# A change to a kernel

A Trainium2 kernel in raw Bass. Each change is traced through the code before it is run; then its result is given, and at the end why.

## The inputs

From the reference program:

~~~python
D_MODEL = 1024
BATCH = 1
SEQ = 128
DEPTH = 2
DEC_BATCH = 1
DEC_SEQ = 256
PAST_LEN = 128
GRID_W = 64
HEAD_DIM = 64
N_Q_HEADS = 8
N_KV_HEADS = 2
GROUP = N_Q_HEADS // N_KV_HEADS
ATT_W = N_Q_HEADS * HEAD_DIM
KV_W = N_KV_HEADS * HEAD_DIM
N_FREQ = HEAD_DIM // 4
ROPE_THETA = 10000.0
CONV_W = 512
POOL_W = 512
POOL_SIZES = (2, 4, 8, 16)
POOL_GROUPS = 4
POOL_GC = POOL_W // POOL_GROUPS
N_BRANCH = 4
BRANCH_W = 512
D_FF = -(-(8 * D_MODEL) // (3 * 256)) * 256
BLOCK = 128
WINDOW = 128
EPS = 1e-6
NEG = -1e30
kernel_name = "hybrid_diffusion_prefix_trunk_step"
_drawn_inputs = setup_inputs
def setup_inputs(seed: int = 0) -> dict:
    key = jax.random.key(seed)
    ks = jax.random.split(key, 32)
    n = lambda k, s, sc: jax.random.normal(k, s, jnp.float32) * sc
    n_in = 2 * ATT_W + 4 * KV_W + 3 * CONV_W + POOL_W + N_BRANCH * D_MODEL
    cshape = (DEC_BATCH, DEPTH, PAST_LEN, N_KV_HEADS, HEAD_DIM)
    return {
        'x_prompt': n(ks[0], (BATCH, SEQ, D_MODEL), 1.0),
        'x_sample': n(ks[1], (DEC_BATCH, DEC_SEQ, D_MODEL), 1.0),
        'cache_k_attn': n(ks[2], cshape, 1.0),
        'cache_v_attn': n(ks[3], cshape, 1.0),
        'cache_k_win': n(ks[4], cshape, 1.0),
        'cache_v_win': n(ks[5], cshape, 1.0),
        'c': n(ks[6], (DEC_BATCH, D_MODEL), 1.0),
        'c_ctx': n(ks[7], (D_MODEL,), 1.0),
        'w_mod': n(ks[8], (DEPTH, D_MODEL, 6 * D_MODEL), 0.5 * D_MODEL ** -0.5),
        'b_mod': n(ks[9], (DEPTH, 6 * D_MODEL), 0.01),
        'g_mix': 1.0 + n(ks[10], (DEPTH, D_MODEL), 0.02),
        'g_ffn': 1.0 + n(ks[11], (DEPTH, D_MODEL), 0.02),
        'w_in': n(ks[12], (DEPTH, D_MODEL, n_in), D_MODEL ** -0.5),
        'gq_attn': 1.0 + n(ks[13], (DEPTH, HEAD_DIM), 0.02),
        'gk_attn': 1.0 + n(ks[14], (DEPTH, HEAD_DIM), 0.02),
        'gq_win': 1.0 + n(ks[15], (DEPTH, HEAD_DIM), 0.02),
        'gk_win': 1.0 + n(ks[16], (DEPTH, HEAD_DIM), 0.02),
        'sink_win': n(ks[17], (DEPTH, N_Q_HEADS), 0.5),
        'conv_w': n(ks[18], (DEPTH, 3, CONV_W), 3 ** -0.5),
        'pool_w': n(ks[19], (DEPTH, POOL_GROUPS, POOL_GC, POOL_GC), POOL_GC ** -0.5),
        'pool_scale': 1.0 + n(ks[20], (DEPTH, POOL_W), 0.1),
        'w_branch': n(ks[21], (DEPTH, N_BRANCH, BRANCH_W, D_MODEL), BRANCH_W ** -0.5),
        'w_out': n(ks[22], (DEPTH, D_MODEL, D_MODEL), D_MODEL ** -0.5),
        'w_gate_up': n(ks[23], (DEPTH, D_MODEL, 2 * D_FF), D_MODEL ** -0.5),
        'w_down': n(ks[24], (DEPTH, D_FF, D_MODEL), D_FF ** -0.5),
    }
def setup_inputs(seed=0):
    import zlib
    import numpy as np
    out = dict(_drawn_inputs(seed))
    spreads = {}
    factors = {'cache_k_attn': 6.536,
     'cache_v_attn': 5.238,
     'cache_k_win': 5.266,
     'cache_v_win': 4.307,
     'b_mod': 3.164,
     'g_mix': 2.835,
     'g_ffn': 7.342,
     'gq_attn': 8.0,
     'gk_attn': 2.848,
     'gq_win': 8.0,
     'gk_win': 2.725,
     'sink_win': 8.0,
     'pool_scale': 2.87}
    for name, (base, spread) in spreads.items():
        noise = np.random.default_rng([zlib.crc32(name.encode()), seed]).standard_normal(out[name].shape)
        drawn = base * np.exp(spread * noise) if base else spread * noise
        out[name] = __import__('jax').numpy.asarray(drawn.astype(out[name].dtype))
    for name, factor in factors.items():
        out[name] = (out[name] * factor).astype(out[name].dtype)
    return out
~~~

## The kernel

This version passes the check below. Parts that the changes do not touch are left out, as marked.

~~~python
from contextlib import ExitStack
import numpy as np
import concourse.bass as bass
import concourse.mybir as mybir
P = 128
F32 = mybir.dt.float32
F32R = mybir.dt.float32r
ALU = mybir.AluOpType
ACT = mybir.ActivationFunctionType
AXX = mybir.AxisListType.X
DEPTH = 2
D = 1024
DC = D // P
T_LAT, T_CTX = 256, 128
T = T_LAT + T_CTX
TT = T // P
PAST = 128
HD = 64
NQ, NKV = 8, 2
# ... lines 20 to 26 left out
D_FF = -(-(8 * D) // (3 * 256)) * 256
FC = D_FF // P
EPS = 1e-6
NEG = -1e30
SCALE = HD ** -0.5
# ... lines 32 to 36 left out
LOOKAHEAD = 3
RING = 4
SLAB = 2048
LAT, CTX = slice(0, T_LAT), slice(T_LAT, T)
V_BMOD, V_GMIX, V_GFFN, V_CONV, V_PSC, V_GAIN = 0, 48, 56, 64, 76, 80
# ... lines 42 to 45 left out
K_HEAD, K_SEL, K_MEAN, K_EDGE = 1024, 1026, 1028, 1029
# ... lines 47 to 76 left out
def plan():
    units, slab_of = [], []
    def add(kind, indices, K, slab):
# ... lines 80 to 86 stand in the diff
        for s in range(2):
            add("norm", (2 + 4 * m + 2 * s, 3 + 4 * m + 2 * s), DC, ("pair", c0 + P * s))
    for s in range(2):
        for kind, c0 in (("u", C_U), ("gb", C_GB), ("gc", C_GC), ("pv", C_PV)):
            add(kind, (2 * s, 2 * s + 1), DC, ("in", c0 + 2 * P * s))
    for b, branch in enumerate((1, 3, 0, 2)):
# ... lines 93 to 99 stand in the diff
        add("a", (2 * s, 2 * s + 1), DC, ("gu", 2 * P * s))
        add("b", (2 * s, 2 * s + 1), DC, ("gu", D_FF + 2 * P * s))
    for s in range(4):
        k0 = 0
        for q, K in enumerate((6, 6, 5, 5)):
# ... lines 105 to 108 left out
    base = {}
    for n, u in enumerate(units):
        base.setdefault(u["kind"], n)
    U = len(units)
    hooks = [[] for _ in range(U)]
# ... lines 114 to 123 left out
    P0, G0 = base["u"], base["gate"]
# ... lines 125 to 144 left out
    done = k = 0
    for n in n_attn:
        done += units[n]["K"]
        while k < len(steps) and (k + 0.5) * weight / len(steps) <= done:
# ... lines 149 to 186 stand in the diff
N_F, N_D = BASE["a"], BASE["down"]
assert U % RING == 0 and S % RING == 0
class Signal:
    def __init__(self, sem, per_layer, before=0, step=1):
        self.sem, self.per_layer, self.before, self.step = sem, per_layer, before, step
    def __call__(self, l, k):
        return self.sem, (l * self.per_layer + (k + self.before + 1)) * self.step
class Steps:
    def __init__(self, sem, sizes, name):
        self.sem, self.sizes, self.name = sem, sizes, name
# ... lines 197 to 205 left out
        what, n, offset = self.marks.pop()
# ... lines 207 to 209 left out
def program(nc, io, sizes):
    with ExitStack() as ctx:
        base = (nc.sbuf_base + 63) // 64 * 64
        top = base
        def place(name, shape, dt=F32, at=None):
            nonlocal top
            size = 4 * int(np.prod(shape[1:]))
            size = (size + 31) // 32 * 32
            if at is None:
                at, top = top, top + size
            place.end = at + size
            return nc.alloc_sbuf_tensor_at(name, shape, dt, offset=at)
        raw = place("raw", [P, RING, SLAB])
# ... lines 223 to 227 left out
        G = top
# ... lines 229 to 232 left out
        Z = G + 2 * 16 * T * 4
# ... lines 234 to 257 left out
        nx = place("nx", [P, 4, T], at=Z)
        nf = place("nf", [P, 4, T], at=place.end)
# ... lines 260 to 285 stand in the diff
        exponent = place("exponent", [P, 1])
        assert top <= nc.sbuf_usable_end, (top, nc.sbuf_usable_end)
# ... lines 288 to 294 left out
        bank = psum("bank", [P, RING, 512])
        sc = psum("sc", [P, 2, 512])
        tr = psum("tr", [P, 2, 512])
# ... lines 298 to 303 stand in the diff
        q_stat = signal("q_stat", 10)
        q_bcast = signal("q_bcast", 10)
        v_turned = signal("v_turned", 2)
        k_turned = signal("k_turned", 2)
        past_turned = signal("past_turned", 2)
# ... lines 309 to 316 stand in the diff
        h_full = signal("h_full", 16)
        h_hi_ready = signal("h_hi_ready", 16)
# ... lines 319 to 321 left out
        past_ready = signal("past_ready", 2)
        exps = signal("exps", 24)
# ... lines 324 to 330 stand in the diff
        pool_hi = signal("pool_hi", 4)
        gate_ready = signal("gate_ready", 32)
# ... lines 333 to 337 left out
        lo_ready = signal("lo_ready", U, before=8)
# ... lines 339 to 345 left out
        v_ready = signal("v_ready", 2)
# ... lines 347 to 353 stand in the diff
        pool_ready = signal("pool_ready", 4)
        pool_split = signal("pool_split", 4)
        merge_done = signal("merge_done", 32)
# ... lines 357 to 359 left out
        ff_split = signal("ff_split", FC)
# ... lines 361 to 365 left out
        x_summed = signal("x_summed", 16, before=8)
# ... lines 367 to 369 left out
        vectors_in = signal("vectors_in", 0, step=16)
        tok_in = signal("tok_in", 0, step=16)
        past_in = signal("past_in", 1, step=16 * 2)
        vals_in = signal("vals_in", 1, step=16 * 2)
        pw_in = signal("pw_in", 1, step=16)
# ... lines 375 to 398 stand in the diff
            if u["shape"] == "pair":
# ... lines 400 to 418 stand in the diff
                def columns(w, c0, n=256, K=DC, r0=0):
                    to = dst[:, 0:K * n].rearrange("p (k c) -> p k c", k=K)
# ... lines 421 to 434 stand in the diff
                    to = dst.rearrange("p (k c) -> p k c", k=DC)
                    c = c0 if per else slice(c0, c0 + 256)
                    load(to[:, 0:4, :], w[:, 0:4, c])
                    load(to[:, 4:8, :], w[:, 4:8, c])
                elif what[0] == "pair":
                    w = io["w_in"][l].rearrange("(k p) c -> p k c", p=P)
                    to = dst.rearrange("p (k g c) -> p k g c", k=DC, g=2)
# ... lines 442 to 450 stand in the diff
                        load(to[:, 2:4, :], w[:, 2:4, c])
# ... lines 452 to 463 left out
                else:
                    _, s4, k0, K = what
                    columns(io["w_down"][l], 256 * s4, K=K, r0=k0)
# ... lines 467 to 472 stand in the diff
            stores = UNITS[N_P + 4]["slab"]
            with sp.Fori(0, DEPTH) as l:
                for s in range(0, a0):
                    if s == stores:
                        for m, name in enumerate(("attn", "win")):
                            sp.wait_ge(*k_out_ready(l, m))
                            sp.dma_start(io["k_" + name][0, l].rearrange("t h c -> t (h c)"), k_out[:, m, :]).then_inc(kv_stored.sem, 16)
# ... lines 480 to 499 left out
        def _(pe):
# ... lines 501 to 534 left out
            def three_units(l, n, chunk_ready):
                for m in range(n, n + 3):
                    pe.wait_ge(*lo_ready(l, m))
                for k in range(DC):
                    pe.wait_ge(*chunk_ready(k))
                    for m in range(n, n + 3):
                        ins = product(out_bank(m), parts(m, k), right_operand(m, k, 0), k == 0, k == DC - 1)
                        if k == DC - 1:
                            ins.then_inc(unit_done.sem, 1)
            def statistics(l, which):
                pe.wait_ge(*x_summed(l, -1 if which == 0 else 7))
                for t in range(TT):
                    ins = pe.matmul(tr[:, 0, t:t + 1], x_acc[:, P * t:P * t + P], const[:, K_MEAN:K_MEAN + 1],
                                    start=True, stop=True)
                ins.then_inc(x_stat.sem, 1)
            def broadcast(l, which):
                pe.wait_ge(*x_rs_ready(l, which))
                for t in range(TT):
# ... lines 553 to 596 stand in the diff
                    pe.matmul(tr[:, 1, 0:T_LAT], const[:, K_PERM:K_PERM + P], q_raw[:, i % 3, LAT], start=True, stop=True)
                    for t in range(TT):
                        ins = pe.matmul(tr[:, 1, T_LAT + 2 * t:T_LAT + 2 * t + 2], q_sq[:, i % 2, P * t:P * t + P],
                                        const[:, K_HEAD:K_HEAD + 2], start=True, stop=True)
                    ins.then_inc(q_stat.sem, 1)
                    reader[1] = q_mixed(l, i)
                elif what == "rnorm":
                    pe.wait_ge(*q_rs_ready(l, i))
                    claim(0)
                    for t in range(TT):
                        for g in range(2):
                            c = 2 * t + g
                            ins = pe.matmul(tr[64 * g:64 * g + 64, 0, P * t:P * t + P],
# ... lines 610 to 650 left out
                elif what == "attn":
# ... lines 652 to 658 left out
                    for b, v in enumerate(tiles):
                        for g in range(2):
                            ins = pe.matmul(tr[64 * g:64 * g + 64, 0, 384:512], vals[:, m, v, 64 * g:64 * g + 64],
                                            prob_t[:, i % 2, g, b, :], start=b == 0, stop=v == tiles[-1])
                    ins.then_inc(attn_out.sem, 1)
                elif what == "pool":
# ... lines 665 to 667 left out
                    for to, at in ((LAT, 16), (CTX, 32 + T_LAT)):
                        ins = pe.matmul(bank[:, n % RING, to], pw[:, i, :], pin[:, i % 2, at:at + to.stop - to.start],
# ... lines 670 to 677 stand in the diff
            pe.wait_ge(*tok_in(0, TT - 1))
            for k in range(DC):
                if k >= RING:
                    pe.wait_ge(*x_ready(0, k - RING - 8))
# ... lines 682 to 688 stand in the diff
                pe.transpose(tr[:, 0, P * l:P * l + NV], vec_raw[:, l, :], const[0:NV, K_ID:K_ID + NV]).then_inc(turned.sem, 1)
                pe.wait_ge(*evicted(0, 2 * l))
                pe.matmul(tr[:, 0, 256 + 4 * l:256 + 4 * l + 4], const[:, K_PERM:K_PERM + P],
# ... lines 692 to 707 stand in the diff
                for n in range(3, N_AC):
# ... lines 709 to 728 left out
                unit(l, N_F + 3)
# ... lines 730 to 739 stand in the diff
                if k >= RING:
                    pe.wait_ge(*evicted(0, 2 * DEPTH + (k - RING)))
                for c in range(4):
                    ins = pe.transpose(bank[:, k % RING, P * c:P * c + P],
                                       x[:, 4 * (k % 2) + c, P * (k // 2):P * (k // 2) + P], ident)
                ins.then_inc(turned.sem, 1)
        @block.scalar
        def _(act):
# ... lines 748 to 754 left out
            def post(l, n, it=0, per=0):
# ... lines 756 to 796 left out
                elif kind == "a":
                    act.activation(ff_t[:, i % 2, :], ps, ACT.Tanh, scale=0.5).then_inc(ff_tanh.sem, 1)
            def square(l, k):
                act.wait_ge(*x_ready(l, k))
# ... lines 801 to 812 stand in the diff
                elif what == "cache":
                    act.wait_ge(*past_turned(l, i))
                    act.copy(keys[:, i, 0:PAST], tr[:, 1, 0:P]).then_inc(past_ready.sem, 1)
                elif what == "scores":
                    act.wait_ge(*max_ready(l, i))
                    if i >= 2:
                        act.wait_ge(*probs_turned(l, i - 2))
                    nk = PAST + T_LAT if i % 3 < 2 else T_CTX
                    for g in range(2):
                        ins = act.activation(prob[:, i % 2, g, 0:nk], sc[:, g, 0:nk], ACT.Exp, scale=SCALE,
                                             bias=s_nm[i % 2][:, g:g + 1], accum_out=s_sum[i % 2][:, g:g + 1])
                    ins.then_inc(exps.sem, 1)
                    if i >= 12:
                        act.activation(s_se, s_sd, ACT.Exp).then_inc(sink_exp.sem, 1)
                elif what == "probsT":
                    act.wait_ge(*probs_turned(l, i))
                    if i >= 2:
                        act.wait_ge(*attn_out(l, i - 2))
                    nb = 3 if i % 3 < 2 else 1
                    act.copy(prob_t[:, i % 2, :, 0:nb, :], tr[:, :, 0:P * nb].rearrange("p g (b q) -> p g b q", b=nb))\
                        .then_inc(probs_t_ready.sem, 1)
                elif what == "attn":
                    m, c, t = i // 12, i % 12 // 3, i % 3
                    act.wait_ge(*attn_out(l, i))
                    act.copy(br_hi[:, 8 + 4 * m + c, P * t:P * t + P], tr[:, 0, 384:512]).then_inc(attn_hi.sem, 1)
                elif what == "conv":
                    act.wait_ge(*conv_ready(l, i))
                    act.copy(br_hi[:, i, LAT], cy[:, i % 2, 0:T_LAT])
                    act.copy(br_hi[:, i, CTX], cy[:, i % 2, T_LAT + 1:T + 1]).then_inc(conv_hi.sem, 1)
                elif what == "poolsplit":
                    act.wait_ge(*pooled(l, i))
                    n = BASE["pv"] + 8 * (i // 2) + i % 2
                    act.activation(br_hi[:, 4 + i, :], bank[:, n % RING, 0:T], ACT.Identity,
                                   scale=vec[:, V_PSC + i:V_PSC + i + 1]).then_inc(pool_hi.sem, 1)
            def norm(l, which):
# ... lines 848 to 852 left out
                for d in range(DC):
                    act.wait_ge(*x_normed(l, 8 * which + d))
                    if d >= 4:
                        act.wait_ge(*h_ready(l, 8 * which + d - 4))
                    for c, part in enumerate((LAT, CTX)):
                        ins = act.activation(nf[:, d % 4, part], nx[:, d % 4, part], ACT.Identity,
                                             scale=gain[:, which, d, c:c + 1], bias=modc[:, shift + d, c:c + 1])
                    ins.then_inc(h_full.sem, 1)
                    if d:
# ... lines 862 to 877 stand in the diff
            for k in range(DC):
                act.wait_ge(*x_ready(0, k - 8))
# ... lines 880 to 888 stand in the diff
                for n in range(0, N_AC):
                    slot(l, n)
                with act.Fori(0, 2) as it:
# ... lines 892 to 899 stand in the diff
                norm(l, 1)
# ... lines 901 to 908 left out
        def _(dve):
# ... lines 910 to 957 left out
            def after_split(l, n, it, per):
# ... lines 959 to 987 left out
                elif kind == "pv":
# ... lines 989 to 1005 left out
                    for at, m in ((16, T_LAT), (32 + T_LAT, T_CTX)):
                        ins = dve.scalar_tensor_tensor(p[:, at:at + m], src[:, at:at + m], 1.0 / w, p[:, at:at + m],
                                                       ALU.mult, ALU.subtract)
                    ins.then_inc(pool_ready.sem, 1)
                elif kind == "proj" and i >= 8:
                    d = i % 8
# ... lines 1012 to 1027 stand in the diff
                    own, other = vec[:, gi:gi + 1], vec[:, gi + 4:gi + 5]
                    dve.wait_ge(*q_stat(l, i))
                    if i >= 2:
                        dve.wait_ge(*q_rs_ready(l, i - 2))
                    dve.tensor_scalar(q_ms[i % 2], tr[:, 1, T_LAT:T_LAT + 6], EPS, None, ALU.add).then_inc(q_ms_ready.sem, 1)
# ... lines 1033 to 1096 left out
                elif what == "poolsplit":
                    n = BASE["pv"] + 8 * (i // 2) + i % 2
                    dve.wait_ge(*pool_hi(l, i))
                    lo_part(br_lo[:, 4 + i, :], bank[:, n % RING, 0:T], br_hi[:, 4 + i, :],
                            vec[:, V_PSC + i:V_PSC + i + 1]).then_inc(pool_split.sem, 1)
            def mean_square(l, which):
                dve.wait_ge(*x_stat(l, which))
# ... lines 1104 to 1110 stand in the diff
                def low(d):
                    dve.wait_ge(*h_hi_ready(l, 8 * which + d))
                    lo_part(h_lo[:, d, :], nf[:, d % 4, :], h_hi[:, d, :]).then_inc(h_ready.sem, 1)
                dve.wait_ge(*x_bcast(l, which))
                for d in range(DC):
                    if d >= 4:
                        dve.wait_ge(*h_full(l, 8 * which + d - 4))
                    dve.tensor_tensor(nx[:, d % 4, :], x[:, d, :], tr[:, 0, 0:T], ALU.mult).then_inc(x_normed.sem, 1)
                    if d >= 2:
                        low(d - 2)
# ... lines 1121 to 1132 stand in the diff
            dve.wait_ge(*cond_tanh(0, 1))
            s = chain.made(dve.scalar_tensor_tensor(cond_t[:, 0, :], cond_t[:, 0, :], 1.0, cond_t[:, 1, :], ALU.add, ALU.mult))
# ... lines 1135 to 1138 left out
            for k in range(DC):
                dve.wait_ge(*turned(0, 1 + k))
                dve.tensor_copy(x[:, k, :], bank[:, k % RING, 0:T]).then_inc(x_ready.sem, 1)
            for l in range(DEPTH):
                dve.wait_ge(*turned(0, 1 + DC + 2 * l))
                dve.tensor_copy(vec_all[:, l, 0:NV], tr[:, 0, P * l:P * l + NV]).then_inc(evicted.sem, 1)
# ... lines 1145 to 1151 stand in the diff
                dve.wait_ge(*vec_ready(l, 0))
                s = chain.made(dve.tensor_scalar(nsink[:, :], sink[:, bass.ds(l, 1), :].rearrange("p a v -> p (a v)"),
# ... lines 1154 to 1161 stand in the diff
                for n in range(0, N_AC):
                    slot(l, n)
# ... lines 1164 to 1190 left out
        def _(pool):
            chain = Steps(pool_step, sizes, "pool")
            def add_square(l, k):
# ... lines 1194 to 1196 left out
                if k % 8 == 1:
                    pool.tensor_tensor(x_acc[:, :], x_sq[:, 0, :], x_sq[:, 1, :], ALU.add).then_inc(x_summed.sem, 2)
                    return
                pool.wait_ge(*x_summed(l, k - 1))
                pool.tensor_tensor(x_acc[:, :], x_acc[:, :], x_sq[:, k % 2, :], ALU.add).then_inc(x_summed.sem, 1)
# ... lines 1202 to 1207 stand in the diff
            with pool.Fori(0, DEPTH) as l:
                rms(l, 0)
# ... lines 1210 to 1230 left out
SHAPES_OUT = {
# ... lines 1232 to 1237 left out
    io = {n: nc.dram_tensor(f"in_{n}", s, F32, kind="ExternalInput").ap() for n, s in shapes.items()}
# ... lines 1239 to 1254 left out
~~~

## The check

Each version is built for the chip and then run in the instruction-level simulator with its race detector on. The run must end, and the outputs must be finite and agree with the reference within bounds. A version can fail by a data race, a semaphore race, a deadlock, NaN or inf, wrong values, a read of memory that it has not written, or a refusal by the build. The simulator fills memory that was never written with NaN and refuses most reads of bytes that still belong to an earlier tile. The race detector takes semaphore waits and drains, with what follows from them, as order. Queue order serves between TensorE's matmuls and transposes, except in the row-tile case below; on another engine it does not order a compute instruction's write after an earlier compute instruction's read, whatever the distance. It also counts as data races, when nothing orders them, two engines on one PSUM bank and 32-partition quadrant, reads included; two matmuls from different row tiles of one tiling mode into one bank and quadrant; and two Pool instructions in which different Q7 cores both read or both write the same 16 partitions, the cores being counted from each operand's start partition. A wait on an engine's compute instruction covers its earlier compute instructions. Most reads of SBUF or PSUM bytes last written under another tensor's name are refused, padding included.

## Change 1, to the kernel above

~~~diff
--- before.py
+++ after.py
@@ -80,7 +80,7 @@
         slab_of.append(slab)
         for j, i in enumerate(indices):
             units.append(dict(kind=kind[j] if isinstance(kind, tuple) else kind, i=i, K=K,
-                              part=j, slab_no=len(slab_of) - 1, shape=slab[0]))
+                              part=j, slab=len(slab_of) - 1, shape=slab[0]))
     for m, c0 in enumerate((C_KVA, C_KVC)):
         add(("norm", "v"), (m, m), DC, ("in", c0))
     for m, c0 in enumerate((C_QA, C_QC)):
@@ -93,7 +93,8 @@
         for half in range(2):
             for s in (2 * half, 2 * half + 1):
                 add("gate", (8 * b + 2 * s, 8 * b + 2 * s + 1), DC, ("in", C_GL + branch * D + 2 * P * s))
-            add("proj", [8 * b + 4 * half + d for d in range(4)], 4, ("heads" if b > 1 else "branch", branch, half))
+            for d in (4 * half, 4 * half + 2):
+                add("proj", (8 * b + d, 8 * b + d + 1), 4, ("heads" if b > 1 else "branch", branch, P * d))
     for s in range(4):
         add("out", (2 * s, 2 * s + 1), DC, ("out", s))
     for s in range(FC // 2):
@@ -149,38 +150,21 @@
             hooks[n].extend(steps[k])
             k += 1
     assert k == len(steps)
-    p = 16
-    for n in range(P0, G0):
-        hooks[n].append(("mod", p))
-        hooks[n + 1].insert(0, ("sel", p))
-        p += 1
-    for b in range(4):
-        for x in (2, 4, 9, 12):
-            hooks[G0 + 16 * b + x].append(("mod", p))
-            hooks[G0 + 16 * b + x + 1].insert(0, ("sel", p))
-            p += 1
-    assert p == 48
-    slabs = [("mod", m) for m in range(8)]
-    where, taken = {}, 0
-    def upto(n):
-        nonlocal taken
-        while taken <= units[min(n, U - 1)]["slab_no"]:
-            where[taken] = len(slabs)
-            slabs.append(("w", taken))
-            taken += 1
-    for n in range(U):
-        upto(n + LOOKAHEAD)
-        for what, i in hooks[n]:
-            if what == "mod" and i % 2 == 0:
-                slabs.append(("mod", i // 2))
-    for u in units:
-        u["slab"] = where[u["slab_no"]]
+    AC = G0 + 32
+    for x, at in enumerate((3, 5, 8, 10, 12, 14)):
+        hooks[AC + at - 2].insert(0, ("load", x))
+        hooks[AC + at].append(("mod", x))
+        hooks[AC + at + 1].insert(0, ("sel", x))
+    F = base["a"] + 4
+    hooks[F] += [("load", 12), ("load_next", 0)]
+    hooks[F + 3] += [("mod", 12), ("mod_next", 0), ("load_next", 1)]
+    hooks[F + 5] += [("sel", 12), ("sel_next", 0), ("mod_next", 1)]
+    hooks[F + 7] += [("sel_next", 1)]
     last_unit = {}
     for n, u in enumerate(units):
-        last_unit[u["slab_no"]] = n
-    mod_slab = {i: s for s, (kind, i) in enumerate(slabs) if kind == "mod"}
-    return units, slab_of, slabs, hooks, base, last_unit, mod_slab
-UNITS, SLAB_OF, SLABS, HOOKS, BASE, LAST_UNIT, MOD_SLAB = plan()
+        last_unit[u["slab"]] = n
+    return units, slab_of, hooks, base, last_unit
+UNITS, SLABS, HOOKS, BASE, LAST_UNIT = plan()
 U, S = len(UNITS), len(SLABS)
 N_Q, N_P, N_G = 0, BASE["u"], BASE["gate"]
 N_AC, N_O = N_G + 32, BASE["out"]
@@ -260,26 +244,31 @@
         tok = place("tok", [P, TT, D], at=G)
         vec_raw = place("vec_raw", [NV, DEPTH, P], at=G + TT * D * 4)
         c_raw = place("c_raw", [2 * DC, P], at=place.end)
+        start_w = place("start_w", [P, 4, SLAB], at=place.end)
+        assert place.end <= Z
+        q_at = top
         q = place("q", [P, 8, T])
-        x_sq = place("x_sq", [P, 2, T], at=top - 8 * T * 4)
+        x_sq = place("x_sq", [P, 2, T], at=q_at)
         x_acc = place("x_acc", [P, T], at=place.end)
         keys = place("keys", [P, 2, PAST + T])
         vals = place("vals", [P, 2, 1 + TT, KVW])
         A0 = top
         prob = place("prob", [P, 2, 2, PAST + T_LAT])
         prob_t = place("prob_t", [P, 2, 2, 3, P])
-        ff_t = place("ff_t", [P, 2, T], at=A0)
+        mod_w = place("mod_w", [P, 2, SLAB], at=q_at + 3 * T * 4)
+        next_row = place("next_row", [P, 2, 2 * P], at=place.end)
+        ff_t = place("ff_t", [P, 2, T], at=place.end)
         ff_s = place("ff_s", [P, 2, T], at=place.end)
         ff_f = place("ff_f", [P, 2, T], at=place.end)
         assert place.end <= top
         const = place("const", [P, NK])
         cond = place("cond", [P, DC, 32])
-        cond_t = place("cond_t", [P, 2, 2 * DC], at=A0)
+        cond_t = place("cond_t", [P, 2, 2 * DC], at=A0 + 4096)
         vec_all = place("vec_all", [P, DEPTH, NVX])
         vec = place("vec", [P, NVX])
         modc = place("modc", [P, 48, 2])
         gain = place("gain", [P, 2, DC, 2])
-        mod_row = place("mod_row", [P, 2, P])
+        mod_row = place("mod_row", [P, 2, 2 * P])
         sink = place("sink", [P, DEPTH, NQ])
         nsink = place("nsink", [P, NQ])
         st = place("st", [P, 64])
@@ -298,6 +287,9 @@
         def signal(name, per_layer, before=0, step=1):
             return Signal(ctx.enter_context(nc.semaphore(name)), per_layer, before, step)
         slab_in = [signal(f"slab_in{s}", S // RING, step=32) for s in range(RING)]
+        start_in = [signal(f"start_in{s}", 0, step=32) for s in range(6)]
+        mod_in = [signal(f"mod_in{s}", (10, 6)[s], step=32) for s in range(2)]
+        next_in = signal("next_in", 8, step=32)
         unit_done = signal("unit_done", U, before=RING)
         x_stat = signal("x_stat", 2)
         x_bcast = signal("x_bcast", 2)
@@ -309,8 +301,10 @@
         scores = signal("scores", 24)
         probs_turned = signal("probs_turned", 24)
         attn_out = signal("attn_out", 24)
-        mod_sum = signal("mod_sum", 48)
-        mod_col = signal("mod_col", 48)
+        mod_sum = signal("mod_sum", 16)
+        mod_col = signal("mod_col", 16)
+        next_sum = signal("next_sum", 8, before=8)
+        next_col = signal("next_col", 8, before=8)
         pooled = signal("pooled", 4)
         turned = signal("turned", 0)
         hi_ready = signal("hi_ready", U)
@@ -324,7 +318,8 @@
         sink_exp = signal("sink_exp", 12)
         probs_t_ready = signal("probs_t_ready", 24)
         attn_hi = signal("attn_hi", 24)
-        mod_row_ready = signal("mod_row_ready", 48)
+        mod_row_ready = signal("mod_row_ready", 16)
+        next_row_ready = signal("next_row_ready", 8, before=8)
         conv_in = signal("conv_in", 8)
         pool_in = signal("pool_in", 4)
         conv_hi = signal("conv_hi", 4)
@@ -347,7 +342,8 @@
         max_ready = signal("max_ready", 24)
         probs_ready = signal("probs_ready", 24)
         attn_ready = signal("attn_ready", 24)
-        mod_ready = signal("mod_ready", 48)
+        mod_ready = signal("mod_ready", 16)
+        next_ready = signal("next_ready", 8, before=8)
         gain_ready = signal("gain_ready", 2)
         conv_ready = signal("conv_ready", 4)
         conv_split = signal("conv_split", 4)
@@ -375,24 +371,45 @@
         kv_stored = signal("kv_stored", 1, step=16 * 4)
         y_stored = signal("y_stored", 0, step=16)
         block = ctx.enter_context(nc.Block())
-        def load_vector(act, k):
-            l, k = divmod(k, 10)
-            to = vec_raw[:, l, :]
+        def load_vector(engine, k):
             rows = [
                 (V_BMOD, 48, io["b_mod"]), (V_GMIX, 8, io["g_mix"]), (V_GFFN, 8, io["g_ffn"]),
                 (V_CONV, 12, io["conv_w"]), (V_PSC, 4, io["pool_scale"]),
             ]
             if k < 5:
                 r, n, src = rows[k]
-                src = src[l].rearrange("a (k p) -> (a k) p", p=P) if k == 3 else src[l].rearrange("(k p) -> k p", p=P)
-                act.dma_start(to[r:r + n, :], src).then_inc(vectors_in.sem, 16)
+                src = src.rearrange("l a (k p) -> (a k) l p", p=P) if k == 3 else src.rearrange("l (k p) -> k l p", p=P)
+                engine.dma_start(vec_raw[r:r + n, :, :], src).then_inc(vectors_in.sem, 16)
             elif k < 9:
                 g = k - 5
-                src = io[("gq_attn", "gk_attn", "gq_win", "gk_win")[g]][l:l + 1, :]
-                act.dma_start(to[V_GAIN + g:V_GAIN + g + 1, :].rearrange("a (r c) -> a r c", r=2),
-                              src.unsqueeze(1).broadcast_to([1, 2, HD])).then_inc(vectors_in.sem, 16)
+                src = io[("gq_attn", "gk_attn", "gq_win", "gk_win")[g]].unsqueeze(1).unsqueeze(0)
+                engine.dma_start(vec_raw[V_GAIN + g:V_GAIN + g + 1, :, :].rearrange("a l (r c) -> a l r c", r=2),
+                                 src.broadcast_to([1, DEPTH, 2, HD])).then_inc(vectors_in.sem, 16)
             else:
-                act.dma_start(sink[:, l, :], io["sink_win"][l:l + 1, :].broadcast_to([P, NQ])).then_inc(vectors_in.sem, 16)
+                src = io["sink_win"].rearrange("l h -> (l h)").unsqueeze(0)
+                engine.dma_start(sink[:, :, :].rearrange("p l h -> p (l h)"), src.broadcast_to([P, DEPTH * NQ]))\
+                    .then_inc(vectors_in.sem, 16)
+        next_bank = [sc[:, 1, :], tr[:, 1, :]]
+        start_bank = [tr[:, 0, :], tr[:, 1, :], sc[:, 0, :], sc[:, 1, :]]
+        def mod_index(i, it):
+            return i + it * 6 if i < 12 else 12 + it
+        def mod_load_index(i, it):
+            return i // 2 + it * 3 if i < 12 else 6 + it
+        def run_hooks(engine, l, n, it, hook, takes):
+            hooks = HOOKS[n]
+            for what, i in hooks:
+                if not what.endswith("_next"):
+                    hook(l, what, i, it)
+            following = [h for h in hooks if h[0] in takes]
+            if following:
+                with engine.If(l < DEPTH - 1):
+                    for what, i in following:
+                        hook(l, what, i, it)
+        def load_mod(engine, w, l, columns, done):
+            src = io["w_mod"][l].rearrange("(k p) c -> p k c", p=P)
+            to = w.rearrange("p (k c) -> p k c", k=DC)
+            for k in (slice(4, 8), slice(0, 4)):
+                engine.dma_start(to[:, k, :], src[:, k, columns]).then_inc(done, 16)
         def weights_of(n, to):
             u = UNITS[n]
             K, j, slot = u["K"], u["part"], u["slab"] % RING
@@ -400,19 +417,13 @@
                 dst = to[:, n % RING, :].rearrange("p (k g c) -> p k g c", k=DC, g=2)
                 return dst, raw[:, slot, :].rearrange("p (k g i c) -> p k g i c", k=DC, g=2, i=2)[:, :, :, j, :]
             dst = to[:, n % RING, 0:K * P].rearrange("p (k c) -> p k c", k=K)
-            cols = 512 if u["kind"] == "proj" else 256
-            return dst, raw[:, slot, 0:K * cols].rearrange("p (k c) -> p k c", k=K)[:, :, P * j:P * j + P]
+            return dst, raw[:, slot, 0:K * 2 * P].rearrange("p (k c) -> p k c", k=K)[:, :, P * j:P * j + P]
         @block.sync
         def _(sp):
             def slab(l, s, it=0, per=0):
-                slot, kind, i = s % RING, *SLABS[s]
-                before = s - RING
-                bkind, bi = SLABS[before % S]
-                if bkind == "mod":
-                    sp.wait_ge(*mod_sum(l, 2 * bi + 1 + it * (per // 2)))
-                else:
-                    wrap = U if before < 0 else 0
-                    sp.wait_ge(*lo_ready(l, LAST_UNIT[bi] - wrap + it * (2 * per)))
+                slot = s % RING
+                before, wrap = (s - RING) % S, U if s < RING else 0
+                sp.wait_ge(*lo_ready(l, LAST_UNIT[before] - wrap + it * (2 * per)))
                 dst, done = raw[:, slot, :], slab_in[slot].sem
                 def load(to, rows):
                     sp.dma_start(to, rows).then_inc(done, 16)
@@ -421,14 +432,7 @@
                     a = w.rearrange("(k p) c -> p k c", p=P)[:, r0:r0 + K, c0 if isinstance(c0, slice) else slice(c0, c0 + n)]
                     load(to[:, 0:K // 2, :], a[:, 0:K // 2, :])
                     load(to[:, K // 2:K, :], a[:, K // 2:K, :])
-                if kind == "mod":
-                    w = io["w_mod"][l].rearrange("(k p) c -> p k c", p=P)
-                    to = dst.rearrange("p (k c) -> p k c", k=DC)
-                    c = bass.ds(256 * i + it * 512, 256) if per else slice(256 * i, 256 * i + 256)
-                    load(to[:, 0:4, :], w[:, 0:4, c])
-                    load(to[:, 4:8, :], w[:, 4:8, c])
-                    return
-                what = SLAB_OF[i]
+                what = SLABS[s]
                 if what[0] == "in":
                     c0 = bass.ds(what[1] + it * (2 * D), 256) if per else what[1]
                     w = io["w_in"][l].rearrange("(k p) c -> p k c", p=P)
@@ -442,9 +446,9 @@
                     for g in (1, 0):
                         load(to[:, :, g, :], w[:, :, what[1] + 256 * g:what[1] + 256 * g + P])
                 elif what[0] in ("branch", "heads"):
-                    _, branch, hf = what
-                    to = dst.rearrange("p (k c) -> p k c", k=4)
-                    c = slice(512 * hf, 512 * hf + 512)
+                    _, branch, c0 = what
+                    to = dst[:, 0:4 * 256].rearrange("p (k c) -> p k c", k=4)
+                    c = slice(c0, c0 + 256)
                     if what[0] == "branch":
                         w = io["w_branch"][l, branch].rearrange("(k p) c -> p k c", p=P)
                         load(to[:, 0:2, :], w[:, 0:2, c])
@@ -467,6 +471,11 @@
             sp.dma_start(const[:, :], io["const"]).then_inc(loaded.sem, 16)
             sp.dma_start(c_raw[0:DC, :], io["c"].rearrange("a (k p) -> (a k) p", p=P)).then_inc(loaded.sem, 16)
             sp.dma_start(c_raw[DC:2 * DC, :], io["c_ctx"].rearrange("(k p) -> k p", p=P)).then_inc(loaded.sem, 16)
+            for g in range(8):
+                if g >= 6:
+                    sp.wait_ge(*next_sum(0, g - 6 - 8))
+                w = start_w[:, g % 6, :] if g % 6 < 4 else mod_w[:, g % 6 - 4, :]
+                load_mod(sp, w, 0, slice(256 * g, 256 * g + 256), start_in[g % 6].sem)
             a0, a1 = UNITS[N_AC]["slab"], UNITS[N_O]["slab"]
             f1, d0 = UNITS[N_F + 4]["slab"], UNITS[N_D]["slab"]
             assert (a1 - a0) == 16 and (d0 - f1) == 20
@@ -553,44 +562,40 @@
                     ins = pe.matmul(tr[:, 0, P * t:P * t + P], x_rs[:, t:t + 1].broadcast_to([P, P]), ident,
                                     start=True, stop=True)
                 ins.then_inc(x_bcast.sem, 1)
-            def mod_place(p):
-                return sc[:, p % 2, :] if p < 16 else tr[:, 1, 384:512]
-            def mod(l, p, it=0):
-                m = p // 2
-                s = MOD_SLAB[m]
-                if p % 2 == 0:
-                    pe.wait_ge(*slab_in[s % RING](l, s // RING + it * 2))
-                if p >= 40:
-                    pe.wait_ge(*mod_ready(l, p - 1 + it * 4))
-                elif p >= 16:
-                    claim(1)
-                    reader[1] = mod_row_ready(l, p)
-                elif p >= 2:
-                    pe.wait_ge(*mod_ready(l, p - 2))
-                w = raw[:, s % RING, :].rearrange("p (k c) -> p k c", k=DC)
-                out = mod_place(p)
+            def mod_matmul(out, w, done):
+                w = w.rearrange("p (k c) -> p k c", k=DC)
                 for k in range(DC):
                     j = k % 4
-                    ins = pe.matmul(out[32 * j:32 * j + 32, 0:P], cond[:, k, :], w[:, k, P * (p % 2):P * (p % 2) + P],
-                                    start=k < 4, stop=k >= 4)
-                ins.then_inc(mod_sum.sem, 1)
-            def sel(l, p, it=0):
-                pe.wait_ge(*mod_row_ready(l, p + it * 4))
-                out = mod_place(p)
-                if 16 <= p < 40:
-                    claim(1)
-                    reader[1] = mod_ready(l, p)
-                pe.matmul(out[:, 0:2], mod_row[:, p % 2, :], const[:, K_SEL:K_SEL + 2], start=True,
-                          stop=True).then_inc(mod_col.sem, 1)
+                    ins = pe.matmul(out[32 * j:32 * j + 32, 0:2 * P], cond[:, k, :], w[:, k, :], start=k < 4, stop=k >= 4)
+                ins.then_inc(done, 1)
+            def mod_select(out, row, done):
+                for y in range(2):
+                    ins = pe.matmul(out[:, 2 * y:2 * y + 2], row[:, P * y:P * y + P], const[:, K_SEL:K_SEL + 2],
+                                    start=True, stop=True)
+                ins.then_inc(done, 1)
             reader = {}
             def claim(b):
                 if reader.get(b):
                     pe.wait_ge(*reader[b])
             def hook(l, what, i, it):
                 if what == "mod":
-                    mod(l, i, it)
+                    f, slot = mod_index(i, it), i % 2
+                    pe.wait_ge(*mod_in[slot](l, mod_load_index(i, it)))
+                    if i >= 12:
+                        pe.wait_ge(*mod_ready(l, f - 1))
+                    elif i >= 2:
+                        pe.wait_ge(*mod_ready(l, f - 2))
+                    mod_matmul(sc[:, slot, :], mod_w[:, slot, :], mod_sum.sem)
                 elif what == "sel":
-                    sel(l, i, it)
+                    pe.wait_ge(*mod_row_ready(l, mod_index(i, it)))
+                    mod_select(sc[:, i % 2, :], mod_row[:, i % 2, :], mod_col.sem)
+                elif what == "mod_next":
+                    pe.wait_ge(*next_in(l, i + 2 * it))
+                    pe.wait_ge(*next_ready(l, i + 2 * it - 2))
+                    mod_matmul(next_bank[i], mod_w[:, 1, :], next_sum.sem)
+                elif what == "sel_next":
+                    pe.wait_ge(*next_row_ready(l, i + 2 * it))
+                    mod_select(next_bank[i], next_row[:, i, :], next_col.sem)
                 elif what == "stat":
                     pe.wait_ge(*q_copied(l, i))
                     claim(1)
@@ -670,8 +675,7 @@
                                         start=True, stop=True)
                     ins.then_inc(pooled.sem, 1)
             def after(l, n, it=0):
-                for what, i in HOOKS[n]:
-                    hook(l, what, i, it)
+                run_hooks(pe, l, n, it, hook, ("mod_next", "sel_next"))
             pe.nop().then_inc(unit_done.sem, RING)
             pe.wait_ge(*loaded(0, 2))
             pe.transpose(tr[:, 1, 0:2 * DC], c_raw[:, :], const[0:2 * DC, K_ID:K_ID + 2 * DC]).then_inc(turned.sem, 1)
@@ -682,7 +686,7 @@
                 for t in range(TT):
                     ins = pe.transpose(bank[:, k % RING, P * t:P * t + P], tok[:, t, P * k:P * k + P], ident)
                 ins.then_inc(turned.sem, 1)
-            pe.wait_ge(*vectors_in(0, 10 * DEPTH - 1))
+            pe.wait_ge(*vectors_in(0, 9))
             for l in range(DEPTH):
                 if l:
                     pe.wait_ge(*evicted(0, 2 * l - 1))
@@ -692,16 +696,21 @@
                           vec_all[:, l, V_GAIN:V_GAIN + 4], start=True, stop=True).then_inc(turned.sem, 1)
             pe.wait_ge(*evicted(0, 2 * DEPTH - 1))
             pe.wait_ge(*cond_ready(0, 1))
+            for g in range(10):
+                if g < 8:
+                    pe.wait_ge(*start_in[g % 6](0, g // 6))
+                    if g >= 4:
+                        pe.wait_ge(*next_ready(0, g - 4 - 8))
+                    w = start_w[:, g % 6, :] if g % 6 < 4 else mod_w[:, g % 6 - 4, :]
+                    mod_matmul(start_bank[g % 4], w, next_sum.sem)
+                if g >= 2:
+                    pe.wait_ge(*next_row_ready(0, g - 2 - 8))
+                    mod_select(start_bank[(g - 2) % 4], next_row[:, g % 2, :], next_col.sem)
             with pe.Fori(0, DEPTH) as l:
                 reader.clear()
+                pe.wait_ge(*next_ready(l, -4))
                 statistics(l, 0)
-                for p in range(16):
-                    mod(l, p)
-                    if p:
-                        sel(l, p - 1)
-                    if p == 3:
-                        broadcast(l, 0)
-                sel(l, 15)
+                broadcast(l, 0)
                 three_units(l, N_Q, lambda k: h_ready(l, k))
                 for n in range(0, 3):
                     after(l, n)
@@ -730,10 +739,12 @@
                 with pe.Fori(0, 4) as it:
                     for n in range(N_F + 4, N_F + 12):
                         unit(l, n, it, 8)
+                        after(l, n, it)
                 for n in range(N_F + 36, N_D):
                     unit(l, n)
-                pe.wait_ge(*ff_split(l, FC - 1))
                 for n in range(N_D, U):
+                    if n < N_D + 8 and n % 2 == 0:
+                        pe.wait_ge(*ff_split(l, UNITS[n]["k0"] + UNITS[n]["K"] - 1))
                     unit(l, n)
             pe.wait_ge(*x_ready(DEPTH - 1, 15))
             for k in range(2 * TT):
@@ -801,12 +812,31 @@
                 act.wait_ge(*x_summed(l, k - 2))
                 act.activation(x_sq[:, k % 2, :], x[:, k % 8, :], ACT.Square).then_inc(x_squared.sem, 1)
             def hook(l, what, i, it):
-                if what == "mod":
-                    act.wait_ge(*mod_sum(l, i + it * 4))
+                if what == "load":
+                    f, slot = mod_index(i, it), i % 2
+                    if i < 2:
+                        act.wait_ge(*attn_ready(l, 23))
                     if i >= 2:
-                        act.wait_ge(*mod_col(l, i - 2 + it * 4))
-                    src = sc[:, i % 2, 0:P] if i < 16 else tr[:, 1, 384:512]
-                    act.copy(mod_row[:, i % 2, :], src).then_inc(mod_row_ready.sem, 1)
+                        act.wait_ge(*mod_sum(l, f - (2 if i < 12 else 1)))
+                    columns = bass.ds(256 * (8 + i) + it * (6 * 256), 256) if i < 12 else bass.ds(256 * 20 + it * 256, 256)
+                    load_mod(act, mod_w[:, slot, :], l, columns, mod_in[slot].sem)
+                elif what == "mod":
+                    f = mod_index(i, it)
+                    act.wait_ge(*mod_sum(l, f))
+                    if i >= 2:
+                        act.wait_ge(*mod_col(l, f - (2 if i < 12 else 1)))
+                    act.copy(mod_row[:, i % 2, :], sc[:, i % 2, 0:2 * P]).then_inc(mod_row_ready.sem, 1)
+                elif what == "load_next":
+                    k = i + 2 * it
+                    if i:
+                        act.wait_ge(*next_sum(l, k - 1))
+                    else:
+                        act.wait_ge(*mod_sum(l, 11))
+                    load_mod(act, mod_w[:, 1, :], (l + 1) % DEPTH, bass.ds(256 * i + it * 512, 256), next_in.sem)
+                elif what == "mod_next":
+                    act.wait_ge(*next_sum(l, i + 2 * it))
+                    act.wait_ge(*next_col(l, i + 2 * it - 2))
+                    act.copy(next_row[:, i, :], next_bank[i][:, 0:2 * P]).then_inc(next_row_ready.sem, 1)
                 elif what == "kout":
                     act.wait_ge(*k_turned(l, i))
                     act.copy(k_out[:, i, :], tr[:, 1, 0:P]).then_inc(k_out_ready.sem, 1)
@@ -862,16 +892,13 @@
                         round_chunk(d - 1)
                 round_chunk(DC - 1)
             def slot(l, n, it=0, per=0, spi=0, ahead=True):
+                run_hooks(act, l, n, it, hook, ("load_next", "mod_next"))
                 if ahead:
                     split(l, n + LOOKAHEAD, it, per, spi)
                 post(l, n, it, per)
-                for what, i in HOOKS[n]:
-                    hook(l, what, i, it)
             for t in range(TT):
                 rows = io["x_sample"][0, P * t:P * t + P, :] if t < 2 else io["x_prompt"][0]
                 act.dma_start(tok[:, t, :], rows).then_inc(tok_in.sem, 16)
-            for k in range(10 * DEPTH):
-                load_vector(act, k)
             act.wait_ge(*turned(0, 0))
             act.activation(cond_t[:, 0, :], tr[:, 1, 0:2 * DC], ACT.Tanh, scale=0.5).then_inc(cond_tanh.sem, 1)
             act.copy(cond_t[:, 1, :], tr[:, 1, 0:2 * DC]).then_inc(cond_tanh.sem, 1)
@@ -880,9 +907,12 @@
                 if k >= 2:
                     act.wait_ge(*x_summed(0, k - 2 - 8))
                 act.activation(x_sq[:, k % 2, :], x[:, k, :], ACT.Square).then_inc(x_squared.sem, 1)
+            for g in range(8):
+                act.wait_ge(*next_sum(0, g - 8))
+                if g >= 2:
+                    act.wait_ge(*next_col(0, g - 2 - 8))
+                act.copy(next_row[:, g % 2, :], start_bank[g % 4][:, 0:2 * P]).then_inc(next_row_ready.sem, 1)
             with act.Fori(0, DEPTH) as l:
-                for p in range(16):
-                    hook(l, "mod", p, 0)
                 for n in range(LOOKAHEAD):
                     split(l, n)
                 norm(l, 0)
@@ -892,8 +922,7 @@
                     for n in range(N_AC, N_AC + 16):
                         slot(l, n, it, 16, 8)
                 for d in range(DC):
-                    if d == 0:
-                        act.wait_ge(*merge_done(l, 31))
+                    act.wait_ge(*merge_done(l, 24 + d))
                     act.mul(br_hi[:, d, :], merged[:, d, :], 0.5).then_inc(merged_hi.sem, 1)
                 for n in range(N_O, N_F):
                     slot(l, n)
@@ -1012,16 +1041,19 @@
                     dve.wait_ge(*made["t"])
                     m = merged[:, d, :]
                     dve.tensor_tensor(m, m, gate_t[:, d % 4, :], ALU.add).then_inc(merge_done.sem, 1)
+            def mod_columns(c, src, b, done):
+                dve.tensor_tensor(modc[:, c, :], src.rearrange("p (y c) -> p y c", c=2),
+                                  b.unsqueeze(2).broadcast_to([P, 2, 2]), ALU.add).then_inc(done, 1)
             def hook(l, what, i, it):
                 if what == "sel":
-                    dve.wait_ge(*mod_col(l, i + it * 4))
-                    src = sc[:, i % 2, 0:2] if i < 16 else tr[:, 1, 384:386]
-                    if i >= 40:
-                        to = modc[:, bass.ds(i + it * 4, 1), :].rearrange("p a c -> p (a c)")
-                        b = vec[:, bass.ds(V_BMOD + i + it * 4, 1)]
-                    else:
-                        to, b = modc[:, i, :], vec[:, V_BMOD + i:V_BMOD + i + 1]
-                    dve.tensor_tensor(to, src, b.broadcast_to([P, 2]), ALU.add).then_inc(mod_ready.sem, 1)
+                    dve.wait_ge(*mod_col(l, mod_index(i, it)))
+                    c = 16 + 2 * i + it * 12 if i < 12 else 40 + it * 2
+                    mod_columns(bass.ds(c, 2), sc[:, i % 2, 0:4], vec[:, bass.ds(c, 2)], mod_ready.sem)
+                elif what == "sel_next":
+                    dve.wait_ge(*next_col(l, i + 2 * it))
+                    c = bass.ds(2 * i + it * 4, 2)
+                    b = vec_all[:, bass.ds((l + 1) % DEPTH, 1), c].rearrange("p a v -> p (a v)")
+                    mod_columns(c, next_bank[i][:, 0:4], b, next_ready.sem)
                 elif what == "stat":
                     g = i if i < 2 else (i - 2) // 4
                     gi = V_GAIN + (2 * g + 1 if i < 2 else 2 * g)
@@ -1104,7 +1136,7 @@
                 dve.tensor_scalar(x_ms, tr[:, 0, 0:TT], EPS, None, ALU.add).then_inc(x_ms_ready.sem, 1)
             def norm(l, which):
                 sc_, g_ = (M_SC1, M_SC2)[which], (V_GMIX, V_GFFN)[which]
-                dve.wait_ge(*mod_ready(l, sc_ + 7))
+                dve.wait_ge(*(next_ready(l, -1) if which == 0 else mod_ready(l, 11)))
                 dve.scalar_tensor_tensor(gain[:, which, :, :], modc[:, sc_:sc_ + 8, :], 1.0,
                                          vec[:, g_:g_ + 8].unsqueeze(2).broadcast_to([P, DC, 2]), ALU.add, ALU.mult)\
                     .then_inc(gain_ready.sem, 1)
@@ -1121,12 +1153,11 @@
                 low(DC - 2)
                 low(DC - 1)
             def slot(l, n, it=0, per=0, ahead=True):
+                run_hooks(dve, l, n, it, hook, ("sel_next",))
                 before_split(l, n, it, per)
                 if ahead:
                     split(l, n + LOOKAHEAD, it, per)
                 after_split(l, n, it, per)
-                for what, i in HOOKS[n]:
-                    hook(l, what, i, it)
             made, ff_made = {}, {}
             dve.nop().then_inc(lo_ready.sem, 8)
             s = chain.made(dve.memset(cond[:, :, :], 0.0))
@@ -1145,7 +1176,10 @@
                 dve.wait_ge(*turned(0, 2 + DC + 2 * l))
                 dve.tensor_copy(vec_all[:, l, NV:NVX], tr[:, 0, 256 + 4 * l:256 + 4 * l + 4]).then_inc(evicted.sem, 1)
             dve.wait_ge(*evicted(0, 2 * DEPTH - 1))
-            dve.wait_ge(*vectors_in(0, 10 * DEPTH - 1))
+            dve.wait_ge(*vectors_in(0, 9))
+            for g in range(8):
+                dve.wait_ge(*next_col(0, g - 8))
+                mod_columns(slice(2 * g, 2 * g + 2), start_bank[g % 4][:, 0:4], vec_all[:, 0, 2 * g:2 * g + 2], next_ready.sem)
             with dve.Fori(0, DEPTH) as l:
                 chain.enter("layer", l)
                 dve.tensor_copy(vec[:, :], vec_all[:, bass.ds(l, 1), :].rearrange("p a v -> p (a v)")).then_inc(vec_ready.sem, 1)
@@ -1154,8 +1188,6 @@
                                                  -1.0, None, ALU.mult))
                 dve.wait_ge(*s)
                 mean_square(l, 0)
-                for p in range(16):
-                    hook(l, "sel", p, 0)
                 for n in range(LOOKAHEAD):
                     split(l, n)
                 norm(l, 0)
@@ -1202,6 +1234,8 @@
             def rms(l, which):
                 pool.wait_ge(*x_ms_ready(l, which))
                 pool.tensor_tensor(x_rs, x_ms, exponent[:, 0:1].broadcast_to([P, TT]), ALU.pow).then_inc(x_rs_ready.sem, 1)
+            for k in range(10):
+                load_vector(pool, k)
             pool.wait_ge(*chain.made(pool.memset(exponent[:, :], -0.5)))
             for k in range(DC):
                 add_square(0, k - 8)
~~~

### Trace

1. The diff, in order.
- plan(): key `slab`; proj slabs go from 4 units to 2; modulation slabs leave the ring; hooks load/mod/sel go in AC, 12 and *_next in the FFN loop.
- SBUF: `start_w` in G; `mod_w` at q_at+3·T·4; `next_row` is new; ff_t/s/f and `cond_t` move; mod_row doubles.
- Semaphores: start_in, mod_in (10,6), next_in, next_*; mod_* fall to 16 per layer.
- Vector loads move to Pool, both layers per DMA.
- SP: slab wait, branch columns, eight start loads.
- PE: 256-column modulation, startup loop, `next_ready(l, -4)`, finer ff_split waits.
- ACT: load and copy hooks, hooks first in the slot, merge_done(24+d).
- DVE: mod_columns, the norm wait, hooks first in the slot.

2. Ring counts. Slabs are 6+8+32+4+22+16 = 88, divisible by 4. a0 = 30 and a1 = 46, so 16; f1 = 52 and d0 = 72, so 20. One AC trip is 16 units and 8 slabs, as spi=8 expects. Every slab now has two units, so `it * (2 * per)` gives 16 with per 8 and 8 with per 4. This closes by arithmetic.

3. Start space. tok 12288 + vec_raw 1024 + c_raw 512 + start_w 32768 = 46592, below Z-G = 49152. From q_at: q 12288, keys 4096, vals 4096, so A0 = q_at+20480. x_sq and x_acc end at 4608, where mod_w begins; mod_w ends at 20992 = A0+512. next_row ends at A0+2560 and ff_f at A0+11776, below A0+12288. cond_t at A0+4096 meets neither mod_w nor next_row.

4. Vector loads. conv_w `l a (k p) -> (a k) l p` has strides 512 and 128 with k=4, which merge. Gains become [1,2,2,64]. Ten increments of 16 equal `vectors_in(0, 9)` = 160. Closed.

5. Startup loop. g=0..5 load four start_w slots and two mod_w slots; g=6 waits for next_sum 1, g=7 for 2. PE g=6 waits start_in[0] at 64. Bank g%4 is reused at g=4 after next_ready 1, whose DVE read is the last of that bank. next_row is rewritten at g=2 after next_col 1. `next_ready(l, -4)` at l=0 is 5, the read of tr[:,0] by g=4, before `statistics` writes that bank. tr[:,1] and sc come later, behind h_ready, which follows all DVE startup reads. No hole.

6. Modulation matmuls. k=0..3 start in four column tiles, k=4..7 add. The Trainium skill's PSUM page keeps has_written per bank and quadrant, so four starts in four quadrants do not clear one another. The two selects use disjoint columns and neither accumulates. Closed.

7. AC trip counts. f = i+6·it runs 0 to 11; slot 0 loads have indices 0..5 and then 6..9 for hook 12, ten in all; slot 1 has six. Columns 16+2i+12it run 16 to 39, then 40+2it to 46 in pairs. Does load 0 at it=1 overwrite mod_w[:,0] under PE's f=4? ACT has already waited mod_sum(l,4) and (l,5) in its copies, so no. Does PE's f=6 overwrite sc[:,0] before DVE's sel 4? PE's unit wait on a lo_ready made after that hook orders it.

8. FFN hooks. load_next 0 for it≥1 waits only `mod_sum(l, 11)`. ACT has passed `next_sum(l, 1+2*it)` in mod_next 1 of the preceding trip, so slot 1 is free. sc[:,1] at k=0 follows PE's `mod_ready(l, 11)` for hook 12 in the same list. The eight next_in groups occur in layer 0 only, and the If guards all three engines alike. Layer 1 wants next_ready 16: 8+8. Closed.

9. merge_done(l, 24+d). It overwrites br_hi 0..7, conv and pool. These branches are b=0 and 1, already consumed before b=3's merge. Finer ff_split waits cover K groups 6, 6, 5, 5. Closed.

10. Hook order in a slot. ACT and DVE now run hooks(n) before their own eviction of n. A hook at n whose PE part needs eviction n would deadlock if the engine that makes this eviction has a part in the hook that waits for PE's. The positions of stat, conv and pool hooks are in left-out lines; the printed new hooks need no such eviction.

11. What does mod_w cover, and who still uses it at AC+1? Slot 0 is q_at+4608..12800: q and 512 bytes of keys. Slot 1 is q_at+12800..20992: the rest of keys, all of vals (q_at+16384..20480), and 512 bytes of prob. The load waits:
`if i < 2: act.wait_ge(*attn_ready(l, 23))`.
That orders PE's reads of q, keys, vals and prob, and the ACT and DVE work before it.

12. Is there a reader of vals that attn_ready does not cover? `kv_stored` has step 16*4, so four stores per layer. Two are printed, from k_out, issued by SP at slab `stores`. The other two must be V, and the signals name v_turned and v_ready but no V staging buffer; this points to stores sourced from vals. Before the change nothing covered vals until the next layer. Now load_mod for i=1, at hook AC+3, writes all of vals from ACT's queue.

13. Is that DMA read ordered before this DMA write? The Trainium skill's DMA page says only a completion semaphore orders two DMAs, not queue or issue order. Completion of V is in kv_stored, and the load hook waits attn_ready, then only mod_sum for i≥2; no printed line makes either follow from V's completion. attn_ready comes from compute. An SP wait on kv_stored before an AC slab could close it transitively, but those lines and the V source line are left out; no printed line does so.

14. Layer-0 cache loads into vals against startup mod_w: their issuing lines are left out. After any wait derived from DVE's layer work they would be ordered.

15. Weighing. Counts, banks and space close, and no certain deadlock appears. The weakest access is load 1 into mod_w[:,1] over vals beside the V store, guarded by attn_ready alone. The forecast is a data race there, tempered by the unseen kv_stored wait and the V source line.

Verdict before the run: it fails with a data race (chance of passing: 42 in 100).

### Result

The version passed the check.

## Why change 1 passed

A near version failed with a data race:

~~~text
PsumBankConflict: PSUM bank conflict (core 0): PE WRITE(tr) and the earlier DVE READ(tr) both use PSUM bank 6, partitions 0-31, and nothing orders them: the earlier instruction is DVE instruction #23 and engine PE is only synchronized with DVE instructions through #20.
Prior Instruction I-7590 : DVE TensorTensor wait:S[next_col]>=7 out=[dt.float32@modc_99_set+24:[[96, 128], [1, 4]]] in=[dt.float32@tr_set:[[1024, 128], [1, 4]], dt.float32@vec_all_97_set+12:[[176, 128], [1, 2], [0, 2]]] op=AluOpType.add  update:S[next_ready]++1
[cut]
~~~

From that version to this one:

~~~diff
--- before.py
+++ after.py
@@ -391,5 +391,5 @@
                     .then_inc(vectors_in.sem, 16)
         next_bank = [sc[:, 1, :], tr[:, 1, :]]
-        start_bank = [sc[:, 0, :], sc[:, 1, :], tr[:, 0, :], tr[:, 1, :]]
+        start_bank = [tr[:, 0, :], tr[:, 1, :], sc[:, 0, :], sc[:, 1, :]]
         def mod_index(i, it):
             return i + it * 6 if i < 12 else 12 + it
@@ -709,4 +709,5 @@
             with pe.Fori(0, DEPTH) as l:
                 reader.clear()
+                pe.wait_ge(*next_ready(l, -4))
                 statistics(l, 0)
                 broadcast(l, 0)
~~~

The tightest place is the handover of `tr[:, 0, :]` from the startup loop to `statistics`. PE's last startup wait on DVE is at g=7, `next_ready(0, g - 4 - 8)`, value 4, so it covers g=0 to 3.

In the near version `tr[:, 0, :]` was third in `start_bank`, hence used by g=2 and 6. DVE's g=6 read waits `next_col`>=7, as in the message. DVE #23 is g=6 and #20 is g=3, exactly value 4. The later PE write to bank 6 is likely the matmul in `statistics`; the message does not name it.

Here `tr[:, 0, :]` serves g=0 and 4, and `pe.wait_ge(*next_ready(l, -4))` asks for 5 at l=0: DVE's g=4 read. Both edits matter: value 5 in the old order would not reach g=6, and the new order without the wait would stop at 4 (neither variant run). g=5 to 7 use other banks, which PE reaches only behind `h_ready`, made after those DVE reads. In layer 1 the wait is 13.

The rule, one PSUM bank and quadrant for two engines only with an order between them, comes from the message, and the Trainium skill's PSUM page agrees.

On a chip. No chip run of this version is shown, and a pass in the simulator leaves that open.

The trace in hindsight. Step 13 went wrong, and step 12 was a guess. Step 12 read the names "v_turned and v_ready but no V staging buffer" as "stores sourced from vals". Neither a V store nor its source is printed, and part of the buffer placement is not printed either, so the missing buffer was no evidence. The printed overlap of `mod_w[:, 1, :]` with all of `vals` is real. The printed guard `act.wait_ge(*attn_ready(l, 23))` covers the compute readers, as step 11 says. The step of `kv_stored`, 16*4, suggests two stores beyond the printed pair, but no printed line shows a DMA reading `vals`, so step 13's race had no printed second access. The detector reported no such race in the passing version; what orders a V store, if one reads `vals`, cannot be told from the print.

Step 5 was right and held the deciding count, 5 for g=4, but step 15 ranked the guess above it. Step 5 left layer 1 uncounted: 13, harmless. The byte and slab counts of steps 2, 3, 7 and 11 recount correctly. Step 10 left hook order open without a finding.

To carry over. When a startup loop rotates PSUM banks and the next phase writes one of them, find the last reader index of that bank and compare it with the highest semaphore value the writer has waited for. Do not build a race on an access that no printed line makes.
